# A change to a kernel

A Trainium2 kernel in raw Bass. Each change is traced through the code before it is run; then its result is given, and at the end why.

## The inputs

From the reference program:

~~~python
D_MODEL = 1024
BATCH = 1
SEQ = 1024
DEPTH = 2
DEC_BATCH = 8
DEC_SEQ = 1
PAST_LEN = 2048
PAGE_SIZE = 128
N_A = (DEPTH + 1) // 2
N_B = DEPTH - N_A
A_HEADS = 4
A_INNER = D_MODEL
A_HDIM = A_INNER // A_HEADS
CONV_W = 4
A_CHUNK = 128
B_GROUPS = ((128, 1), (512, 4), (2048, 16))
N_GROUPS = len(B_GROUPS)
B_HEADS = 4
B_HDIM = D_MODEL // 8
B_WIDTH = B_HEADS * B_HDIM
B_BLOCK = 128
N_MEM = 256
M_HEADS = 4
M_HDIM = D_MODEL // 8
M_WIDTH = M_HEADS * M_HDIM
ROPE_THETA = 10000.0
EPS = 1e-6
A_IN = 3 * A_INNER + 2 * M_WIDTH
B_IN = N_GROUPS * B_WIDTH + B_WIDTH + 2 * M_WIDTH
KV_B = N_GROUPS * 2 * B_WIDTH
kernel_name = 'yoco_mlstm_dilated_attn_step'
~~~

The reference program's inputs, by name, type and shape:

~~~text
x_prompt: float32 [1, 1024, 1024]
x_sample: float32 [8, 1, 1024]
mem_prompt: float32 [1, 256, 1024]
state_conv: float32 [1, 8, 3, 1024]
state_C: float32 [1, 8, 4, 256, 256]
state_n: float32 [1, 8, 4, 256]
state_m: float32 [1, 8, 4]
cache_win0: float32 [8, 128, 2, 4, 128]
cache_win1: float32 [8, 512, 2, 4, 128]
cache_win2: float32 [8, 2048, 2, 4, 128]
cache_mem_kv: float32 [2, 8, 256, 2, 4, 128]
g_pre: float32 [2, 1024]
g_post: float32 [2, 1024]
w_in_a: float32 [1, 1024, 4096]
conv_w_a: float32 [1, 4, 1024]
conv_b_a: float32 [1, 1024]
w_q_a: float32 [1, 4, 256, 256]
w_k_a: float32 [1, 4, 256, 256]
w_v_a: float32 [1, 4, 256, 256]
w_if_a: float32 [1, 3072, 8]
b_if_a: float32 [1, 8]
g_hn_a: float32 [1, 1024]
skip_a: float32 [1, 1024]
w_out_a: float32 [1, 1536, 1024]
g_kv: float32 [1024]
w_kv_b: float32 [1024, 3072]
w_in_b: float32 [1, 1024, 3072]
w_out_b: float32 [1, 1024, 1024]
w_mkv: float32 [2, 1024, 1024]
~~~

## The kernel

This version passes the check below. Parts that the changes do not touch are left out, as marked.

~~~python
import itertools
from contextlib import ExitStack
import concourse.bass as bass
from concourse import mybir
F32 = mybir.dt.float32
BF16 = mybir.dt.bfloat16
ALU = mybir.AluOpType
ACT = mybir.ActivationFunctionType
AX = mybir.AxisListType
P = 128
T = 1024
NS = 8
W = T + NS
# ... lines 14 to 16 left out
H = 4
HP = H * NS
CH = 128
NCH = T // CH
NMEM = 256
# ... lines 22 to 24 left out
NEG = -1e30
ROW_STATE, ROW_CW, ROW_CB, ROW_GPRE, ROW_GPOST, ROW_GHN, ROW_SKIP, ROW_GKV, NROW = 0, 24, 28, 29, 31, 33, 34, 35, 36
C_ID, C_ONE, C_AVG_D, C_AVG_H, C_CAUSAL, C_SEL = 0, 128, 256, 384, 512, 640
# ... lines 28 to 31 left out
        self.sem, self.n = sem, 0
    def up(self, by=1):
        self.n += by
        return self.sem
def build(nc, a, o):
    with ExitStack() as ctx:
# ... lines 38 to 40 left out
        def sig(name):
            if name not in signals:
                signals[name] = Signal(ctx.enter_context(nc.semaphore(name)))
            return signals[name]
        HT = sb("HT", [P, KT * W])
        BIG = sb("BIG", [P, 24 * W])
        WT = 1040
        WK = sb("WK", [P, 8 * WT])
        SLOT = 1536
        NSLOT = 3
        RING = sb("RING", [P, NSLOT * SLOT])
        TRIG = sb("TRIG", [P, 2 * W])
        CST = sb("CST", [P, C_END])
        VEC = sb("VEC", [P, KT, NROW])
        XTRA = sb("XTRA", [P, NCH * 3 * CH])
# ... lines 56 to 59 left out
        SM = sb("SM", [P, 660])
        PS = ctx.enter_context(nc.psum_tensor("PS", [P, 8, 512], F32))
# ... lines 62 to 71 left out
        ident = CST[:, C_ID:C_ID + P]
# ... lines 73 to 87 left out
        SN, TMP32, WK32, NN32 = (XTRA[64:96, at:at + 256] for at in (768, 1024, 1280, 1536))
# ... lines 89 to 93 left out
        MPV = SM[0:H, 120:129]
# ... lines 95 to 97 left out
        CQ = SM[:, 228:292].rearrange("p (v i) -> p v i", v=2)
# ... lines 99 to 186 left out
        ITEM = {it["name"]: n for n, it in enumerate(items)}
        job_done = sig("job_done")
        job_read = {"act": sig("job_read_by_act"), "dve": sig("job_read_by_dve")}
        def slot_of(name):
            return 3 * (JOB[name] % 2)
# ... lines 192 to 197 left out
        def read_of(name):
            r, n = read_count(JOB[name])
            return job_read[r].sem, n
# ... lines 201 to 208 left out
        for n, it in enumerate(items):
# ... lines 210 to 219 left out
        def load_item(sp, name):
# ... lines 221 to 224 left out
            at = (n % NSLOT) * SLOT
# ... lines 226 to 233 left out
        def scale_item(pool, name):
# ... lines 235 to 237 left out
            at = (n % NSLOT) * SLOT
# ... lines 239 to 241 left out
        def ring(name):
            at = (ITEM[name] % NSLOT) * SLOT
# ... lines 244 to 266 left out
        def xt0(kt, lo=0, hi=W):
# ... lines 268 to 353 left out
        def stage0_act(act):
# ... lines 355 to 357 left out
            own = sig("xt_copied")
            own2 = sig("memkv_read")
            def memory_out(l):
                act.wait_ge(sig("memkv_steps").sem, KT * (l + 1))
                for nt in range(2):
                    at = 22 * W if l == 0 else 0
# ... lines 364 to 483 left out
        def stage1_act(act):
# ... lines 485 to 547 left out
            act.dma_start(o["conv_p"][0, 0], UR[0:3, :]).then_inc(sig("conv_saved").sem, 16)
            act.dma_start(o["conv_s"][0, :, 2, :], UR[3:11, :]).then_inc(sig("conv_saved").sem, 16)
            nc.scalar.activation(VS, tiles[:, 4:6, :, T:W], ACT.Copy).then_inc(sig("v_cols").up(), 1)
            act.wait_ge(job_done.sem, done("rows_s"))
            s = slot_of("rows_s")
            nc.scalar.activation(QKVN[:, 0:512], PS[0:HP, s, :], ACT.Copy)
            nc.scalar.activation(QKVN[:, 512:768], PS[0:HP, s + 1, 0:256], ACT.Copy).then_inc(job_read["act"].up(), 1)
# ... lines 555 to 557 left out
        def stage1_dve(dve):
            for j in range(8):
                dve.wait_ge(*read_of(f"u{j}"))
# ... lines 561 to 571 left out
                nc.vector.tensor_scalar(x[:, T:W], new, cw[3], vec(ROW_CB, j), ALU.mult, ALU.add).then_inc(step.up(), 1)
# ... lines 573 to 583 left out
            dve.wait_ge(*read_of("gates"))
            dve.wait_ge(sig("gate_act").sem, 3)
            nc.vector.memset(MPV[:, 0:1], 0.0)
            nc.vector.scalar_tensor_tensor(out=row(1), in0=row(1), scalar=0.0, in1=row(2), op0=ALU.min,
                                           op1=ALU.subtract).then_inc(step.up(), 1)
            dve.wait_ge(step.sem, step.n)
            nc.vector.tensor_copy(SM[0:H, 344:352], row(1, T, W)).then_inc(sig("sample_gates_ready").up(), 1)
            nc.vector.tensor_copy(SM[0:H, 352:360], row(0, T, W)).then_inc(sig("sample_gates_ready").up(), 1)
# ... lines 592 to 598 left out
            nc.vector.tensor_tensor(row(4, 0, T), row(0, 0, T), row(3, 0, T), ALU.subtract).then_inc(sig("a_rows_ready").up(), 1)
            dve.wait_ge(sig("a_rows_ready").sem, sig("a_rows_ready").n)
            for c in range(NCH):
                end = (c + 1) * CH
                nc.vector.tensor_tensor_scan(row(5, c * CH, end), ones[0:H, :], row(4, c * CH, end),
                                             MPV[:, c:c + 1], ALU.mult, ALU.max).then_inc(step.up(), 1)
                dve.wait_ge(step.sem, step.n)
                nc.vector.tensor_tensor(MPV[:, c + 1:c + 2], row(5, end - 1, end), row(3, end - 1, end),
                                        ALU.add).then_inc(step.up(), 1)
                dve.wait_ge(step.sem, step.n)
            m = row(5, 0, T).rearrange("h (c t) -> h c t", c=NCH)
            nc.vector.tensor_scalar(RR[:, :, 0, :], m, -1.0, None, ALU.mult).then_inc(step.up(), 1)
            dve.wait_ge(step.sem, step.n)
            mp = MPV[:, 0:NCH].unsqueeze(2).to_broadcast([H, NCH, CH])
            nc.vector.tensor_tensor(RR[:, :, 1, :], RR[:, :, 0, :], mp, ALU.add)
            nc.vector.tensor_tensor(
                RR[:, :, 2, :], RR[:, :, 0, :], row(3, 0, T).rearrange("h (c t) -> h c t", c=NCH), ALU.subtract).then_inc(sig("rows_ready").up(), 1)
        s_out = sig("outputs_stored")
        CV = 260
        CT = WK[:, 0:2 * H * CV].rearrange("p (h k n) -> p h k n", h=H, k=2)
        BS = WK[:, 2080:5152].rearrange("p (b h x t) -> p b h x t", b=3, h=H, x=2)
        VA = WK[:, 5152:5672].rearrange("p (b n) -> p b n", b=2)
        KW = WK[:, 5672:6184].rearrange("p (b n) -> p b n", b=2)
        DD = WK[:, 6184:6440].rearrange("p (b n) -> p b n", b=2)
# ... lines 623 to 630 stand in the diff
            return BIG[:, at:at + 2 * W].rearrange("p (k n) -> p k n", k=2)[:, :, c * CH:(c + 1) * CH]
        def stage2_sp(sp):
            sp.wait_ge(sig("rows_exp").sem, 1)
# ... lines 634 to 636 left out
            for c in range(NCH):
                if c >= 3:
                    sp.wait_ge(sig("ct_done").sem, H * (c - 2))
# ... lines 640 to 645 stand in the diff
                if c == 0:
                    pool.wait_ge(s_zero.sem, 7)
                row = BS[:, c % 3, :, 0, :]
                nc.gpsimd.tensor_tensor(row, row, causal.unsqueeze(1).to_broadcast([P, H, CH]),
                                        ALU.add).then_inc(sig("rows_masked").up(), 1)
        def stage2_pe(pe):
            pe.wait_ge(*read_of("o0_1"))
            pe.wait_ge(sig("rows_exp").sem, 1)
            for c in range(NCH):
                last = nc.tensor.transpose(PS[:, 5, c * H:(c + 1) * H], RR[:, c, 2, :], ident[0:H, 0:H])
            last.then_inc(sig("floor_turned").up(), 1)
            for n in range(NU + 2):
                if n < NU:
# ... lines 659 to 667 left out
                        pe.wait_ge(sig("kw_ready").sem, n - 1)
                    for kt in range(2):
                        nc.tensor.transpose(PS[:, 2 + n % 2, 256 + kt * P:256 + (kt + 1) * P], v[:, kt, :], ident)
# ... lines 671 to 676 stand in the diff
                    pe.wait_ge(sig("hn_ready").sem, w + 1)
                    for e in range(2):
                        last = nc.tensor.transpose(PS[:, 6 + e, 384:512], HN[:, w % 2, e * P:(e + 1) * P], ident)
                    last.then_inc(sig("h_turned").up(), 1)
                if 1 <= n <= NU:
# ... lines 682 to 689 left out
                    if c > 0:
                        for kt in range(2):
                            last = nc.tensor.matmul(out, QD[:, b, kt, :], CT[:, h, kt, 0:257],
# ... lines 693 to 695 left out
                    if u >= 1:
                        pe.wait_ge(sig("h_copied").sem, u)
                        pe.wait_ge(sig("ct_done").sem, u)
# ... lines 699 to 701 left out
                    last.then_inc(sig("update_done").up(), 1)
        def stage2_act(act):
            act.wait_ge(sig("floor_turned").sem, 1)
            nc.scalar.activation(FLOOR.rearrange("p c h -> p (c h)"), PS[:, 5, 0:NU],
# ... lines 706 to 711 stand in the diff
                    if n >= 2:
                        act.wait_ge(sig("update_done").sem, n - 1)
                    nc.scalar.activation(VA[:, b, 0:256], PS[:, 2 + b, 256:512], ACT.Copy).then_inc(sig("va_ready").up(), 1)
                if n >= 2:
                    w = n - 2
                    act.wait_ge(sig("h_turned").sem, w + 1)
                    nc.scalar.activation(qk_view(w % H, 0, w // H), PS[:, 6:8, 384:512],
                                         ACT.Copy).then_inc(sig("h_copied").up(), 1)
                if n < NU:
# ... lines 721 to 727 left out
                    nc.scalar.activation(KW[:, b, :], PS[:, 2 + b, 0:256], ACT.Copy,
                                         scale=DD[:, b, P - 1:P]).then_inc(sig("kw_ready").up(), 1)
                if 1 <= n <= NU:
# ... lines 731 to 734 left out
                    nc.scalar.activation(HN[:, u % 2, :], PS[:, 4 + u % 2, 0:256], ACT.Copy,
                                         scale=DEN[:, u % 2, 1:2]).then_inc(sig("hn_ready").up(), 1)
        def stage2_dve(dve):
# ... lines 738 to 741 left out
            dve.wait_ge(sig("conv_saved").sem, 32)
            for n in range(NU + 1):
                if n < NU:
                    c, h, b = n // H, n % H, n % 2
                    if h == 0:
                        dve.wait_ge(sig(f"rows{c % 3}_broadcast").sem, 16 * (c // 3 + 1))
                    if n >= 2:
                        dve.wait_ge(sig("num_done").sem, n - 1)
                    nc.vector.tensor_tensor(QD[:, b], qk_view(h, 0, c),
                                            BS[:, c % 3, h, 1, :].unsqueeze(1).to_broadcast([P, 2, CH]), ALU.mult)
                    dve.wait_ge(sig("scores_done").sem, n + 1)
# ... lines 753 to 758 stand in the diff
                    den, inv = PS[:, 4 + b, 256:257], DEN[:, b, 0:1]
                    dve.wait_ge(sig("num_done").sem, u + 1)
                    if u == 0:
                        dve.wait_ge(sig("floor_ready").sem, 1)
                    nc.vector.scalar_tensor_tensor(out=inv, in0=den, scalar=-1.0, in1=FLOOR[:, c, h:h + 1],
# ... lines 764 to 769 left out
                    nc.vector.reciprocal(DEN[:, b, 1:2], inv).then_inc(sig("den_ready").up(), 1)
                    dve.wait_ge(sig("update_done").sem, u + 1)
                    for kt in range(2):
                        new = PS[:, 6 + kt, 0:257]
                        if c == 0:
                            last = nc.vector.tensor_copy(CT[:, h, kt, 0:257], new)
                        else:
                            last = nc.vector.scalar_tensor_tensor(out=CT[:, h, kt, 0:257], in0=CT[:, h, kt, 0:257],
# ... lines 778 to 815 stand in the diff
            for name in ("o0_0", "o0_1", "zg0_0"):
                load_item(sp, name)
            sp.wait_ge(sig("sample_gates_ready").sem, 2)
            sp.dma_start(sg_d.rearrange("x h b -> h x b"), SM[0:H, 344:360].rearrange("h (x b) -> h x b", x=2))\
                .then_inc(sig("gates_saved").sem, 16)
            sp.wait_ge(sig("gates_saved").sem, 16)
            for x in range(2):
                sp.dma_start(SC32[:, 1 + x:2 + x], sg_d[x].rearrange("h (b a) -> (h b) a", a=1))\
                    .then_inc(sig("pair_inputs").sem, 16)
            for h in range(H):
                rows = slice(64 + h * NS, 64 + (h + 1) * NS)
# ... lines 827 to 862 stand in the diff
        def pair_scalars_sp(sp):
            sp.wait_ge(sig("pair_scalars").sem, 1)
            back = sig("pair_saved").sem
            sp.dma_start(qw_d[:, 0:256], QKVN[:, 0:256]).then_inc(back, 16)
            sp.dma_start(qw_d[:, 256:512], WK32).then_inc(back, 16)
# ... lines 868 to 908 stand in the diff
                c = CTP[:, buf, vt * 256:(vt + 1) * 256]
                last = nc.vector.scalar_tensor_tensor(out=c, in0=QWP[:, buf, 256:512], scalar=VS[:, vt, h, b:b + 1],
# ... lines 911 to 933 stand in the diff
        def average(pe, name, h, summed):
            pe.wait_ge(*slot_free(name))
            pe.wait_ge(sig(summed).sem, h + 1)
            for b in range(3):
                last = nc.tensor.matmul(PS[:, slot_of(name) + b, 0:SEG], avg_h,
                                        big(h * 6 + 2, b * SEG, (b + 1) * SEG), start=True, stop=True)
            last.then_inc(job_done.up(), 1)
        def stage3_pe(pe):
            for h in range(H):
                if h > 0:
                    pe_proj(pe, f"o{h}_0", ht)
# ... lines 945 to 950 stand in the diff
        def head3_pe(pe, h):
            if h == 0:
                average(pe, "mean3", 3, "values_summed")
            if h == 1:
                average(pe, "var3", 3, "squares_summed")
        def squares_act(act, h):
            act.wait_ge(*read_of(f"mean{h}"))
            nc.scalar.activation(BIG[:, (h * 6 + 2) * W:(h * 6 + 4) * W], hq(h),
                                 ACT.Square).then_inc(sig("squares").up(), 1)
        def root(act, h):
# ... lines 961 to 964 left out
            act.wait_ge(*read_of(f"var{h}"))
            nc.scalar.activation(wk(7), wk(7), ACT.Exp, scale=-0.5).then_inc(sig("head_root").up(), 1)
        def head3_act(act, h):
            if h == 0:
                squares_act(act, 3)
# ... lines 970 to 977 stand in the diff
                    pair_act(act, next(pairs))
            decay(2)
            for h in range(H):
# ... lines 981 to 986 stand in the diff
                        decay(2)
                    squares_act(act, h - 1)
                for e in range(2):
# ... lines 990 to 996 left out
        def stage3_dve(dve):
            def finish(h):
                dve.wait_ge(sig("head_root").sem, h + 1)
                dve.wait_ge(sig(f"xc_pair{h % 2}").sem, 32 * (h // 2 + 1))
                for e in range(2):
# ... lines 1002 to 1005 left out
                    nc.vector.scalar_tensor_tensor(out=x, in0=wk(2 * (h % 2) + e),
                                                   scalar=vec(ROW_SKIP, j), in1=x,
                                                   op0=ALU.mult, op1=ALU.add).then_inc(step.up(), 1)
                    dve.wait_ge(step.sem, step.n)
                dve.wait_ge(*read_of(f"zg{h}_1"))
                nc.vector.tensor_tensor(hq(h), hq(h), BIG[:, (h * 6 + 4) * W:(h * 6 + 6) * W],
                                        ALU.mult).then_inc(sig("y_ready").up(), 1)
            def sum_squares(h):
                dve.wait_ge(sig("squares").sem, h + 1)
                nc.vector.tensor_tensor(big(h * 6 + 2), big(h * 6 + 2), big(h * 6 + 3),
                                        ALU.add).then_inc(sig("squares_summed").up(), 1)
            def center(h):
                dve.wait_ge(job_done.sem, done(f"mean{h}"))
                for e in range(2):
                    last = nc.vector.tensor_tensor(seg3(big(h * 6 + e)), seg3(big(h * 6 + e)), slot3(f"mean{h}"),
# ... lines 1021 to 1028 stand in the diff
                for i in range(4):
                    pair_dve(dve, h * NS + i)
                if h > 0:
                    center(h - 1)
# ... lines 1033 to 1039 left out
                c1, c2 = (COEF[:, pairs, x].unsqueeze(1).to_broadcast([P, 2, NS]) for x in range(2))
# ... lines 1041 to 1044 left out
                nc.vector.tensor_tensor(t0, CQ[:, :, pairs], c1, ALU.mult)
                nc.vector.tensor_tensor(t1, v, c2, ALU.mult).then_inc(step.up(), 1)
                dve.wait_ge(step.sem, step.n)
                nc.vector.tensor_tensor(
                    hq(h).rearrange("p (v w) -> p v w", v=2)[:, :, T:W], t0, t1, ALU.add).then_inc(sig("hs_sample").up(), 1)
                dve.wait_ge(sig("hs_sample").sem, sig("hs_sample").n)
                dve.wait_ge(*read_of(f"o{h}_1"))
                gate = TRIG[:, 0:2 * W] if h == 0 else BIG[:, (h * 6 + 2) * W:(h * 6 + 4) * W]
                nc.vector.tensor_tensor(hq(h), hq(h), gate, ALU.mult).then_inc(sig("gated").up(), 1)
                dve.wait_ge(sig("gated").sem, sig("gated").n)
                nc.vector.tensor_tensor(big(h * 6 + 2), big(h * 6), big(h * 6 + 1),
                                        ALU.add).then_inc(sig("values_summed").up(), 1)
# ... lines 1057 to 1064 left out
        def attend_pe(pe, name):
            c = ATT[name]
            for i in range(10):
# ... lines 1068 to 1080 left out
                if i >= 2:
# ... lines 1082 to 1086 left out
                    for h in range(H):
                        for t in range(n):
                            at = h * nk + t * P
# ... lines 1090 to 1092 left out
                if 1 <= i < 9:
# ... lines 1094 to 1097 left out
                    for h in range(H):
                        if h % 2 == 0:
                            pe.wait_ge(sig("probs_scaled").sem, 2 * w + 1 + h // 2)
                        for t in range(n):
                            at = (h % 2) * nk + t * P
# ... lines 1103 to 1130 left out
        def attend_dve(dve, name, between=lambda i: None):
            c = ATT[name]
            negmax, total, inv = c["stat"][0], c["stat"][1], c["stat"][2]
            for i in range(10):
                u = c["base"] + i
                if 1 <= i < 9:
                    w, nk = u - 1, c["nk"](i - 1)
                    for half in range(2):
                        at = 4 * (i - 1) + 2 * half
# ... lines 1140 to 1146 left out
                if i < 8:
# ... lines 1148 to 1150 left out
                    own = sig("max_ready")
# ... lines 1152 to 1164 left out
        def samples(name, nt, base, key, value, query, tiles, queries, prods, misc, free, new=None, bank=None,
                    scale=SCALE, by_tile=False):
            m = {}
            at = 0
# ... lines 1169 to 1185 left out
        def sample_load(sp, name, n):
            c = SMP[name]
            n_u = c["nt"] * NS
            s, v, buf = tile_count(c, n)
# ... lines 1190 to 1207 left out
        def samples_pool(pool, name, units):
            c = SMP[name]
            for n in units:
                s, v, buf = tile_count(c, n)
# ... lines 1212 to 1306 left out
        def sample_values_pe(pe, name, n):
# ... lines 1308 to 1314 left out
            sem, v, buf = tile_count(c, n_u + n)
            pe.wait_ge(sem.sem, v)
            for h in range(H):
                at = t * HP + h * NS + b
# ... lines 1319 to 1352 left out
        def memory_jobs(x, l, q_tile, z_tile, w0):
            def pe_part(pe, after_qm=lambda h: None, before=lambda name: None):
# ... lines 1355 to 1366 left out
                for h in range(H):
                    for t in range(2):
                        at = (h % 2) * NMEM + t * P
# ... lines 1370 to 1374 left out
            def act_part(act, after_qm=lambda h: None):
# ... lines 1376 to 1384 left out
                for h in range(H):
# ... lines 1386 to 1388 left out
                    if h == 0:
                        act.wait_ge(job_done.sem, done(f"qs{x}"))
                        rows = TRIG[0:HP, 1100:1100 + P]
# ... lines 1392 to 1415 left out
        def load_memory_kv(sp, l, dst=MKV):
# ... lines 1417 to 1437 left out
        def xt5(kt, lo=0, hi=W):
# ... lines 1439 to 1557 left out
        CLASSES = (1, 4, 8)
# ... lines 1559 to 1614 left out
        def stat_of(a, s):
            i, pair = s // 2, s % 2
# ... lines 1617 to 1637 left out
        def output_rows(g, i):
            w, rows = block_of(g, i, merge_d.rearrange("(j r) g n -> g r j n", r=CLASSES[g])[g])
            return w[rows]
        def turned_v(g, h, i):
            x, rows = block_of(g, i, [natural(big(v_tile(h), 0, T), CLASSES[g])[:, :, r] for r in range(CLASSES[g])])
# ... lines 1643 to 1645 left out
        samples("D", 3, 16, key=lambda b, t: wins[t][b, :, 0, :], value=lambda b, t: wins[t][b, :, 1, :],
                query=lambda b, t: qs_d[2 + t].rearrange("(h b) d -> b h d", b=NS)[b],
                tiles=FREE[0:4], queries=FREE[4:6], prods=FREE[6:8], misc=XTRA[:, 1696:3072], free=None,
# ... lines 1649 to 1654 left out
        def xt7(kt, lo=0, hi=W):
            return big(8 + kt, lo, hi)
        def store_rows(sp, g, i):
            if i not in OWN[g]:
                return
            kn = OWN[g].index(i)
# ... lines 1661 to 1666 left out
        def load_merge(sp, c):
            if c >= 3:
                sp.wait_ge(sig("merged_turned").sem, c - 2)
            sp.dma_start(MERGE[c % 3], merge_d[c * P:(c + 1) * P]).then_inc(sig(f"merge{c % 3}_loaded").sem, 16)
# ... lines 1671 to 1677 stand in the diff
            for n in range(2):
                sp.dma_start(MASKF[n:P:2, M_PAIR:M_END], a["c_masks"][64 * n:64 * (n + 1), M_PAIR:M_END])\
                    .then_inc(sig("layer_b_constants").sem, 16)
            values = iter(range(3 * NS, 6 * NS))
            b_units = iter(range(4 * NS))
            for x in range(NSEG):
# ... lines 1684 to 1695 left out
                if x == SHARES:
                    for n in range(3):
                        sp.wait_ge(*out_stored(2, (6, 7, 5)[n]))
                    for g in range(3):
                        sp.dma_start(STATS[:, :, g, :], merge_d.rearrange("(c p) g n -> p c g n", p=P)[:, :, g, 512:520],
                                     allow_slow_non_contiguous=True).then_inc(sig("stats_loaded").sem, 16)
# ... lines 1702 to 1727 left out
        def move(pool, name):
# ... lines 1729 to 1740 left out
            nc.gpsimd.tensor_tensor(perm(dst[:, 0:T], d), natural(big(tmp, 0, T), d),
                                    natural(big(tmp + 1, 0, T), d), ALU.add).then_inc(sig("rotated").up(), 1)
# ... lines 1743 to 1789 left out
        def memory_keys_pe(pe):
            pe.wait_ge(sig("memory_loaded").sem, 32)
            pe.wait_ge(sig("small_read").sem, 2)
            for h in range(H):
                for t in range(2):
                    at = (h % 2) * NMEM + t * P
                    last = nc.tensor.transpose(PS[:, 3 + h // 2, at:at + P], MKV_B[:, t, h * P:(h + 1) * P], ident)
            last.then_inc(sig("memory_keys_turned").up(), 1)
        def step_pe(pe, g, s):
            u = unit(g, s)
            if s < 16:
                i, pair = s // 2, s % 2
# ... lines 1802 to 1837 left out
            if s >= 2:
                w, i, pair = u - 2, (s - 2) // 2, s % 2
# ... lines 1840 to 1985 left out
        def step_act(act, g, s):
# ... lines 1987 to 2001 left out
            if 1 <= s <= 16:
# ... lines 2003 to 2006 left out
                nc.scalar.activation(PROB_T[:, w % 2, 0:2 * nk], PS[:, 5, 0:2 * nk],
                                     ACT.Copy).then_inc(sig("turned_copied").up(), 1)
        def segment_act(act, x):
# ... lines 2010 to 2029 left out
            nc.scalar.activation(big(tile, b * SEG, (b + 1) * SEG), PS[:, b, 0:SEG],
                                 ACT.Copy).then_inc(sig("segments_read_by_act").up(), 1)
        def merged_act(act, c):
            act.wait_ge(sig(f"merge{c % 3}_loaded").sem, 16 * (c // 3 + 1))
# ... lines 2034 to 2039 left out
        def layer_b_act(act):
            for x in range(NSEG + 1):
# ... lines 2042 to 2045 left out
                if x == TURN_MKV:
                    act.wait_ge(sig("memory_keys_turned").sem, 1)
                    act.wait_ge(*count("out_ready", unit(2, 16)))
                    nc.scalar.activation(MKT_B.rearrange("p (b n) -> p b n", b=2), PS[:, 3:5, :],
                                         ACT.Copy, scale=SCALE).then_inc(sig("memory_keys_ready").up(), 1)
                if x == QUERY_B:
                    act.wait_ge(sig("query_rows_turned").sem, 4)
                    nc.scalar.activation(ROWS_B, PS[0:HP, 5, 0:P], ACT.Copy).then_inc(sig("query_rows_read").up(), 1)
# ... lines 2054 to 2059 left out
                if x == SHARES + 1:
# ... lines 2061 to 2063 left out
                    nc.scalar.activation(BIG[:, 4 * W:8 * W], BIG[:, 4 * W:8 * W],
# ... lines 2065 to 2071 left out
                if x == first_seg("qmB3") + 2:
                    act.wait_ge(*seg_read(x))
                    nc.scalar.activation(HSS.rearrange("p (h b) -> p h b", h=H),
                                         cols4(16, 1, T, W), ACT.Copy).then_inc(sig("query_cols").up(), 1)
            samples_act(act, "B")
            act.wait_ge(*seg_read(NSEG - 1))
            nc.scalar.activation(BIG[:, 20 * W:24 * W], BIG[:, 20 * W:24 * W], ACT.Silu).then_inc(sig("tables_applied").up(), 1)
            samples_turned_act(act, "B")
            out_act(act, "B", 1)
            for t in range(9):
                n = P if t < 8 else NS
# ... lines 2083 to 2089 stand in the diff
                                     PS[0:n, s:s + 2, :], ACT.Copy).then_inc(job_read["act"].up(), 1)
# ... lines 2091 to 2098 stand in the diff
        def step_dve(dve, g, s):
            u = unit(g, s)
            if s < 16:
                i, nk = s // 2, nk_of(g, s // 2)
# ... lines 2103 to 2108 left out
            if g == 3 and s < 16:
                dve.wait_ge(*count("probs_ready", u + 1))
                inv = INV[:, 2 * s:2 * s + 2]
                nc.vector.reciprocal(inv, total).then_inc(step.up(), 1)
# ... lines 2113 to 2117 left out
            if s >= 2:
                w, i, pair = u - 2, (s - 2) // 2, s % 2
                ps = PS[:, 6 + w % 2, 0:2 * P]
                dve.wait_ge(*count("out_ready", w + 1))
                if g < 3:
                    ins = nc.vector.tensor_copy(OUTR[:, i % 3, 2 * P * pair:2 * P * (pair + 1)], ps)
# ... lines 2124 to 2143 left out
        def shares_dve(dve):
            def do(ins):
                ins.then_inc(step.up(), 1)
                dve.wait_ge(step.sem, step.n)
# ... lines 2148 to 2157 left out
            for g in range(3):
                ins = nc.vector.tensor_tensor(total[:, :, g, :], total[:, :, g, :], SHARE[:, :, g, :], ALU.mult)
# ... lines 2160 to 2163 left out
            for g in range(3):
                ins = nc.vector.tensor_tensor(SHARE[:, :, g, :], SHARE[:, :, g, :], top, ALU.mult)
# ... lines 2166 to 2185 left out
        def layer_b_dve(dve):
            def do(ins):
                ins.then_inc(step.up(), 1)
                dve.wait_ge(step.sem, step.n)
            def windows_out(ps):
# ... lines 2191 to 2194 left out
                for g in range(3):
                    p_new = m["turned"][:, (3 + g) * HP:(4 + g) * HP]
                    do(nc.vector.tensor_tensor(t, p_new, KVS[:, g, 1, :], ALU.mult))
                    ins = nc.vector.tensor_tensor(y, y, t, ALU.add)
# ... lines 2199 to 2239 left out
        with nc.Block() as block:
            @block.sync
            def _(sp):
# ... lines 2243 to 2245 left out
                stage2_sp(sp)
                stage2_end_sp(sp)
                stage3_sp(sp)
# ... lines 2249 to 2258 stand in the diff
            def _(pool):
                stage0_pool(pool)
                stage2_pool(pool)
                stage3_pool(pool)
                stage4_pool(pool)
# ... lines 2264 to 2303 left out
def constants():
# ... lines 2305 to 2313 left out
    own = np.where(j <= i, 0.0, NEG)
    pair = np.where((j <= i) & (i // 64 == j // 64), 0.0, NEG)
# ... lines 2316 to 2339 left out
~~~

## The check

Each version is built for the chip and then run in the instruction-level simulator with its race detector on. The run must end, and the outputs must be finite and agree with the reference within bounds. A version can fail by a data race, a semaphore race, a deadlock, NaN or inf, wrong values, a read of memory that it has not written, or a refusal by the build. The simulator fills memory that was never written with NaN and refuses most reads of bytes that still belong to an earlier tile.

## Change 1, to the kernel above

~~~diff
--- before.py
+++ after.py
@@ -623,8 +623,8 @@
         SCT = WK[:, 6440:6696].rearrange("p (b n) -> p b n", b=2)
         QD = WK[:, 6696:7208].rearrange("p (b k n) -> p b k n", b=2, k=2)
         HN = WK[:, 7208:7720].rearrange("p (b n) -> p b n", b=2)
-        FLOOR = SM[:, 132:164].rearrange("p (c h) -> p c h", h=H)
-        DEN = SM[:, 164:168].rearrange("p (b x) -> p b x", b=2)
+        FLOOR = SM[:, 360:392].rearrange("p (c h) -> p c h", h=H)
+        DEN = SM[:, 392:396].rearrange("p (b x) -> p b x", b=2)
         NU = NCH * H
         def qk_view(h, x, c):
             at = (h * 6 + 2 * x) * W
@@ -640,6 +640,11 @@
                 sp.dma_start(BS[:, c % 3].rearrange("p h x t -> p (h x t)"),
                              rr_d[c].rearrange("h x t -> (h x t)").partition_broadcast(P))\
                     .then_inc(sig(f"rows{c % 3}_broadcast").sem, 16)
+                if c == 3:
+                    pair_scalars_sp(sp)
+            sp.wait_ge(sig("states_saved").sem, 128)
+            for i in range(3):
+                pair_load(sp, i)
         def stage2_pool(pool):
             for c in range(NCH):
                 pool.wait_ge(sig(f"rows{c % 3}_broadcast").sem, 16 * (c // 3 + 1))
@@ -671,6 +676,9 @@
                     for kt in range(2):
                         last = nc.tensor.transpose(PS[:, 2 + n % 2, kt * P:(kt + 1) * P], k[:, kt, :], ident)
                     last.then_inc(sig("kv_turned").up(), 1)
+                if n == NU + 1:
+                    for h in range(2):
+                        state_turn_pe(pe, h)
                 if n >= 2:
                     w = n - 2
                     pe.wait_ge(sig("ct_done").sem, w + 1)
@@ -706,6 +714,8 @@
                                  ACT.Copy).then_inc(sig("floor_ready").up(), 1)
             for n in range(NU + 2):
                 b = n % 2
+                if n == 8:
+                    pair_scalars_act(act)
                 if n < NU:
                     c, h = n // H, n % H
                     act.wait_ge(sig("kv_turned").sem, n + 1)
@@ -753,6 +763,8 @@
                     dve.wait_ge(sig("d_ready").sem, n + 1)
                     nc.vector.tensor_tensor(SCT[:, b, :], PS[:, b, 0:CH], DD[:, b, :],
                                             ALU.mult).then_inc(sig("sc_ready").up(), 1)
+                if n in (6, 10):
+                    pair_scalars_dve(dve, (6, 10).index(n))
                 if n >= 1:
                     u = n - 1
                     c, h, b = u // H, u % H, u % 2
@@ -778,38 +790,38 @@
                                                                   scalar=BS[:, c % 3, h, 1, CH - 1:CH], in1=new,
                                                                   op0=ALU.mult, op1=ALU.add)
                     last.then_inc(sig("ct_done").up(), 1)
-        CO = WK[:, 3072:4096 + 1024].rearrange("p (b n) -> p b n", b=2)
+        CO = BIG[:, 20 * W:20 * W + 2048].rearrange("p (h n) -> p h n", h=H)
+        def state_bank(h):
+            return 3 - slot_of("zg0_0") + h if h < 2 else 4 + h
+        def state_turn_pe(pe, h):
+            pe.wait_ge(sig("ct_done").sem, NU - H + h + 1)
+            for vt in range(2):
+                for kt in range(2):
+                    last = nc.tensor.transpose(PS[:, state_bank(h), vt * 256 + kt * P:vt * 256 + (kt + 1) * P],
+                                               CT[:, h, kt, vt * P:(vt + 1) * P], ident)
+            last.then_inc(sig("c_turned").up(), 1)
         def stage2_end_pe(pe):
-            pe.wait_ge(sig("ct_done").sem, NU)
-            for h in range(H):
-                if h >= 2:
-                    pe.wait_ge(sig("c_copied").sem, h - 1)
-                for vt in range(2):
-                    for kt in range(2):
-                        last = nc.tensor.transpose(PS[:, 2 * (h % 2), vt * 256 + kt * P:vt * 256 + (kt + 1) * P],
-                                                   CT[:, h, kt, vt * P:(vt + 1) * P], ident)
-                last.then_inc(sig("c_turned").up(), 1)
-            pe.wait_ge(sig("c_copied").sem, H)
+            pe.wait_ge(sig("h_copied").sem, NU)
+            for h in range(2, H):
+                state_turn_pe(pe, h)
         def stage2_end_act(act):
-            own = sig("c_copied")
             for h in range(H):
                 act.wait_ge(sig("c_turned").sem, h + 1)
-                if h >= 2:
-                    act.wait_ge(sig(f"rows{h % 2}_out").sem, 16)
-                nc.scalar.activation(CO[:, h % 2, 0:512], PS[:, 2 * (h % 2), :], ACT.Copy).then_inc(own.up(), 1)
-                act.wait_ge(own.sem, own.n)
+                nc.scalar.activation(CO[:, h, :], PS[:, state_bank(h), :], ACT.Copy).then_inc(sig("c_copied").up(), 1)
+            for h in range(H):
+                act.wait_ge(sig("c_copied").sem, h + 1)
                 act.dma_start(o["C_p"][0, 0, h].rearrange("(v p) k -> p v k", p=P),
-                              CO[:, h % 2, 0:512].rearrange("p (v k) -> p v k", v=2))\
-                    .then_inc(sig(f"rows{h % 2}_out").sem, 16)
+                              CO[:, h, :].rearrange("p (v k) -> p v k", v=2)).then_inc(sig("states_saved").sem, 16)
         def stage2_end_sp(sp):
             sp.wait_ge(sig("ct_done").sem, NU)
             for h in range(H):
                 for kt in range(2):
                     sp.dma_start(o["n_p"][0, 0, h, kt * P:(kt + 1) * P].rearrange("(p a) -> p a", a=1),
-                                 CT[:, h, kt, 256:257]).then_inc(sig("n_saved").sem, 16)
-            sp.dma_start(o["m_p"].rearrange("a b h -> h (a b)"), MPV[:, NCH:NCH + 1]).then_inc(sig("n_saved").sem, 16)
-        CTP, QWP, PRP = (WK[:, 4 * WT + at:4 * WT + at + 1024].rearrange("p (b n) -> p b n", b=2)
-                         for at in (0, 1024, 2048))
+                                 CT[:, h, kt, 256:257]).then_inc(sig("states_saved").sem, 16)
+            sp.dma_start(o["m_p"].rearrange("a b h -> h (a b)"), MPV[:, NCH:NCH + 1]).then_inc(sig("states_saved").sem, 16)
+        CTP, QWP = (XTRA[:, :].rearrange("p (b n) -> p b n", b=3)[:, :, at:at + 512] for at in (0, 512))
+        PRP = WK[:, 4 * WT:4 * WT + 1024].rearrange("p (b n) -> p b n", b=2)
+        STATES = 128 + 16 * (2 * H + 1) + 16 * H
         def hq(h):
             return BIG[:, h * 6 * W:(h * 6 + 2) * W]
         def gates_sp(sp):
@@ -827,36 +839,38 @@
                 sp.dma_start(XTRA[rows, 768:1024], a["state_n"][0, :, h, :]).then_inc(sig("pair_inputs").sem, 16)
                 sp.dma_start(XTRA[rows, 1792:1793], a["state_m"][0, :, h:h + 1],
                              allow_slow_non_contiguous=True).then_inc(sig("pair_inputs").sem, 16)
-        def pair_scalars_dve(dve):
+        def pair_scalars_dve(dve, part):
             def col(i, n=1):
                 return SC32[:, i:i + n]
             def do(ins):
                 ins.then_inc(step.up(), 1)
                 dve.wait_ge(step.sem, step.n)
-            dve.wait_ge(*read_of("rows_s"))
-            dve.wait_ge(sig("pair_inputs").sem, 16 * 10)
             q, k = QKVN[:, 0:256], QKVN[:, 256:512]
-            do(nc.vector.tensor_tensor(col(3), col(1), col(0), ALU.add))
-            do(nc.vector.tensor_tensor(col(4), col(3), col(2), ALU.max))
-            nc.vector.tensor_tensor(col(5), col(3), col(4), ALU.subtract)
-            nc.vector.tensor_tensor(col(6), col(2), col(4), ALU.subtract)
-            nc.vector.tensor_scalar(col(7), col(4), -1.0, None, ALU.mult).then_inc(sig("pair_exp_args").up(), 1)
-            nc.vector.tensor_tensor_reduce(TMP32, q, k, 1.0, 0.0, ALU.mult, ALU.add, col(8))
-            do(nc.vector.tensor_tensor_reduce(NN32, q, SN, 1.0, 0.0, ALU.mult, ALU.add, col(9)))
-            dve.wait_ge(sig("pair_exp").sem, 1)
-            do(nc.vector.tensor_tensor(col(10), col(8), col(6), ALU.mult))
-            do(nc.vector.scalar_tensor_tensor(out=col(11), in0=col(9), scalar=col(5), in1=col(10), op0=ALU.mult,
-                                              op1=ALU.add))
-            do(nc.vector.scalar_tensor_tensor(out=col(12), in0=col(11), scalar=-1.0, in1=col(7), op0=ALU.mult,
-                                              op1=ALU.max))
-            do(nc.vector.tensor_tensor(col(12), col(11), col(12), ALU.max))
-            do(nc.vector.reciprocal(col(12), col(12)))
-            nc.vector.tensor_tensor(col(13), col(5), col(12), ALU.mult)
-            nc.vector.tensor_tensor(col(14), col(10), col(12), ALU.mult)
-            nc.vector.tensor_copy(col(15), col(5))
-            do(nc.vector.tensor_scalar(WK32, k, col(6), None, ALU.mult))
-            nc.vector.scalar_tensor_tensor(out=NN32, in0=SN, scalar=col(5), in1=WK32,
-                                           op0=ALU.mult, op1=ALU.add).then_inc(sig("pair_scalars").up(), 1)
+            if part == 0:
+                dve.wait_ge(*read_of("rows_s"))
+                dve.wait_ge(sig("pair_inputs").sem, 16 * 10)
+                do(nc.vector.tensor_tensor(col(3), col(1), col(0), ALU.add))
+                do(nc.vector.tensor_tensor(col(4), col(3), col(2), ALU.max))
+                nc.vector.tensor_tensor(col(5), col(3), col(4), ALU.subtract)
+                nc.vector.tensor_tensor(col(6), col(2), col(4), ALU.subtract)
+                nc.vector.tensor_scalar(col(7), col(4), -1.0, None, ALU.mult).then_inc(sig("pair_exp_args").up(), 1)
+                nc.vector.tensor_tensor_reduce(TMP32, q, k, 1.0, 0.0, ALU.mult, ALU.add, col(8))
+                do(nc.vector.tensor_tensor_reduce(NN32, q, SN, 1.0, 0.0, ALU.mult, ALU.add, col(9)))
+            else:
+                dve.wait_ge(sig("pair_exp").sem, 1)
+                do(nc.vector.tensor_tensor(col(10), col(8), col(6), ALU.mult))
+                do(nc.vector.scalar_tensor_tensor(out=col(11), in0=col(9), scalar=col(5), in1=col(10), op0=ALU.mult,
+                                                  op1=ALU.add))
+                do(nc.vector.scalar_tensor_tensor(out=col(12), in0=col(11), scalar=-1.0, in1=col(7), op0=ALU.mult,
+                                                  op1=ALU.max))
+                do(nc.vector.tensor_tensor(col(12), col(11), col(12), ALU.max))
+                do(nc.vector.reciprocal(col(12), col(12)))
+                nc.vector.tensor_tensor(col(13), col(5), col(12), ALU.mult)
+                nc.vector.tensor_tensor(col(14), col(10), col(12), ALU.mult)
+                nc.vector.tensor_copy(col(15), col(5))
+                do(nc.vector.tensor_scalar(WK32, k, col(6), None, ALU.mult))
+                nc.vector.scalar_tensor_tensor(out=NN32, in0=SN, scalar=col(5), in1=WK32,
+                                               op0=ALU.mult, op1=ALU.add).then_inc(sig("pair_scalars").up(), 1)
         def pair_scalars_act(act):
             act.wait_ge(sig("pair_exp_args").sem, 1)
             nc.scalar.activation(SC32[:, 5:8], SC32[:, 5:8], ACT.Exp).then_inc(sig("pair_exp").up(), 1)
@@ -868,41 +882,45 @@
             sp.dma_start(cf_d, SC32[:, 13:16]).then_inc(back, 16)
             for h in range(H):
                 rows = slice(64 + h * NS, 64 + (h + 1) * NS)
-                sp.dma_start(o["n_s"][0, :, h, :], XTRA[rows, 1536:1792]).then_inc(sig("nm_saved").sem, 16)
+                sp.dma_start(o["n_s"][0, :, h, :], XTRA[rows, 1536:1792]).then_inc(sig("states_saved").sem, 16)
                 sp.dma_start(o["m_s"][0, :, h:h + 1], XTRA[rows, 1796:1797],
-                             allow_slow_non_contiguous=True).then_inc(sig("nm_saved").sem, 16)
+                             allow_slow_non_contiguous=True).then_inc(sig("states_saved").sem, 16)
             sp.wait_ge(sig("pair_saved").sem, 48)
             sp.dma_start(COEF, cf_d.rearrange("i k -> (i k)").partition_broadcast(P)
-                         .rearrange("p (i k) -> p i k", k=3)).then_inc(sig("coef_loaded").sem, 16)
+                         .rearrange("p (i k) -> p i k", k=3)).then_inc(sig("pair_inputs").sem, 16)
+        def pairs_stored(i):
+            return sig(f"rows{i % 3}_out").sem, 16 * (i // 3 + 1)
         def pair_load(sp, i):
-            h, b, buf = i // NS, i % NS, i % 2
-            if i >= 2:
-                sp.wait_ge(sig(f"rows{buf}_out").sem, 32 + 16 * (i // 2))
+            h, b, buf = i // NS, i % NS, i % 3
+            if i >= 3:
+                sp.wait_ge(*pairs_stored(i - 3))
             s = sig(f"pair{buf}_loaded").sem
             sp.dma_start(CTP[:, buf, :].rearrange("p (v k) -> p v k", v=2),
                          a["state_C"][0, b, h].rearrange("(v p) k -> p v k", p=P)).then_inc(s, 16)
             sp.dma_start(QWP[:, buf, :], qw_d[i].partition_broadcast(P)).then_inc(s, 16)
         def pair_store(sp, i):
-            h, b, buf = i // NS, i % NS, i % 2
+            h, b, buf = i // NS, i % NS, i % 3
             sp.wait_ge(sig("pair_done").sem, i + 1)
             sp.dma_start(o["C_s"][0, b, h].rearrange("(v p) k -> p v k", p=P),
                          CTP[:, buf, :].rearrange("p (v k) -> p v k", v=2)).then_inc(sig(f"rows{buf}_out").sem, 16)
         def pair_pool(pool, i):
-            buf = i % 2
-            pool.wait_ge(sig(f"pair{buf}_loaded").sem, 32 * (i // 2 + 1))
+            buf = i % 3
+            pool.wait_ge(sig(f"pair{buf}_loaded").sem, 32 * (i // 3 + 1))
             if i >= 2:
                 pool.wait_ge(sig("cq_done").sem, i - 1)
-            v2 = lambda x: x[:, buf, :].rearrange("p (v k) -> p v k", v=2)
+            else:
+                pool.wait_ge(sig("update_done").sem, NU)
             nc.gpsimd.tensor_tensor(
-                v2(PRP), v2(CTP), QWP[:, buf, 0:256].unsqueeze(1).to_broadcast([P, 2, 256]), ALU.mult).then_inc(sig("prod_done").up(), 1)
+                PRP[:, i % 2, :].rearrange("p (v k) -> p v k", v=2), CTP[:, buf, :].rearrange("p (v k) -> p v k", v=2),
+                QWP[:, buf, 0:256].unsqueeze(1).to_broadcast([P, 2, 256]), ALU.mult).then_inc(sig("prod_done").up(), 1)
         def pair_act(act, i):
             act.wait_ge(sig("prod_done").sem, i + 1)
-            nc.scalar.activation(CTP[:, i % 2, :], CTP[:, i % 2, :], ACT.Copy,
+            nc.scalar.activation(CTP[:, i % 3, :], CTP[:, i % 3, :], ACT.Copy,
                                  scale=COEF[:, i, 2:3]).then_inc(sig("c_decayed").up(), 1)
         def pair_dve(dve, i):
-            h, b, buf = i // NS, i % NS, i % 2
+            h, b, buf = i // NS, i % NS, i % 3
             dve.wait_ge(sig("prod_done").sem, i + 1)
-            nc.vector.tensor_reduce(CQ[:, :, i:i + 1], PRP[:, buf, :].rearrange(
+            nc.vector.tensor_reduce(CQ[:, :, i:i + 1], PRP[:, i % 2, :].rearrange(
                 "p (v k) -> p v k", v=2), AX.X, ALU.add).then_inc(sig("cq_done").up(), 1)
             dve.wait_ge(sig("c_decayed").sem, i + 1)
             for vt in range(2):
@@ -911,23 +929,18 @@
                                                       in1=c, op0=ALU.mult, op1=ALU.add)
             last.then_inc(sig("pair_done").up(), 1)
         def stage3_sp(sp):
-            pair_scalars_sp(sp)
+            sp.wait_ge(sig("c_copied").sem, H)
+            sp.wait_ge(sig("states_saved").sem, 128 + 16 * (2 * H + 1))
             for i in range(H * NS):
                 h = i // NS
-                if i == 0:
-                    sp.wait_ge(sig("n_saved").sem, 16 * 9)
-                    sp.wait_ge(sig("rows0_out").sem, 32)
-                    sp.wait_ge(sig("rows1_out").sem, 32)
-                if i >= 2:
-                    pair_store(sp, i - 2)
-                pair_load(sp, i)
+                pair_store(sp, i)
+                if 1 <= i < H * NS - 2:
+                    pair_load(sp, i + 2)
                 if i % NS == NS - 2:
                     if h >= 2:
                         sp.wait_ge(sig("y_ready").sem, h - 1)
                     for e in range(2):
                         sp.dma_start(wk(2 * (h % 2) + e), xc_d[2 * h + e]).then_inc(sig(f"xc_pair{h % 2}").up(16), 16)
-            for i in (30, 31):
-                pair_store(sp, i)
         def stage3_pool(pool):
             for i in range(H * NS):
                 pair_pool(pool, i)
@@ -945,6 +958,8 @@
                     pe_proj(pe, f"o{h}_1", ht)
                     average(pe, f"mean{h - 1}", h - 1, "values_summed")
                 pe_proj(pe, f"zg{h}_0", ht)
+                if h == 0:
+                    pe.wait_ge(sig("c_copied").sem, H)
                 if h > 0:
                     average(pe, f"var{h - 1}", h - 1, "squares_summed")
                 pe_proj(pe, f"zg{h}_1", ht)
@@ -970,8 +985,7 @@
             if h == 1:
                 root(act, 3)
         def stage3_act(act):
-            pair_scalars_act(act)
-            act.wait_ge(sig("coef_loaded").sem, 16)
+            act.wait_ge(sig("pair_inputs").sem, 16 * 11)
             pairs = iter(range(H * NS))
             def decay(n):
                 for _ in range(n):
@@ -981,6 +995,8 @@
                 if h > 0:
                     for e in range(2):
                         act.wait_ge(job_done.sem, done(f"o{h}_{e}"))
+                        if h == H - 1 and e == 0:
+                            act.wait_ge(sig("states_saved").sem, STATES)
                         nc.scalar.activation(seg3(big(h * 6 + 2 + e)), slot3(f"o{h}_{e}"),
                                              ACT.Sigmoid).then_inc(job_read["act"].up(), 1)
                         load_ahead(act, f"o{h}_{e}")
@@ -1021,8 +1037,7 @@
                                                    ALU.subtract)
                 last.then_inc(job_read["dve"].up(), 1)
                 sum_squares(h)
-            pair_scalars_dve(dve)
-            dve.wait_ge(sig("coef_loaded").sem, 16)
+            dve.wait_ge(sig("pair_inputs").sem, 16 * 11)
             dve.wait_ge(sig("v_cols").sem, 1)
             dve.wait_ge(sig("h_copied").sem, NU)
             for h in range(H):
@@ -1671,7 +1686,8 @@
         def layer_b_sp(sp):
             for n in TILES[:3]:
                 load_item(sp, n)
-            sp.wait_ge(sig("nm_saved").sem, 16 * 8)
+            for i in range(H * NS - 3, H * NS):
+                sp.wait_ge(*pairs_stored(i))
             sp.wait_ge(sig("sample_out_read").sem, 1)
             sp.dma_start(TRIG[:, :], a["c_trig"]).then_inc(sig("layer_b_constants").sem, 16)
             sp.dma_start(MASKF[:, 0:M_PAIR], a["c_masks"][:, 0:M_PAIR]).then_inc(sig("layer_b_constants").sem, 16)
@@ -2083,7 +2099,7 @@
                 name = f"yt{t}"
                 act.wait_ge(job_done.sem, done(name))
                 if t >= 2:
-                    act.wait_ge(sig(f"rows{t % 2}_out").sem, 288 + 16 * (t // 2))
+                    act.wait_ge(sig(f"rows{t % 2}_out").sem, 176 + 16 * (t // 2))
                 s = slot_of(name)
                 row = WK[0:n, (t % 2) * WT:(t % 2) * WT + D]
                 nc.scalar.activation(row.rearrange("p (b n) -> p b n", b=2),
@@ -2091,8 +2107,8 @@
                 act.wait_ge(*read_of(name))
                 dst = o["y_prompt"][0, t * P:(t + 1) * P, :] if t < 8 else o["y_sample"].rearrange("b t d -> (b t) d")
                 act.dma_start(dst, row).then_inc(sig(f"rows{t % 2}_out").sem, 16)
-            act.wait_ge(sig("rows0_out").sem, 288 + 16 * 5)
-            act.wait_ge(sig("rows1_out").sem, 288 + 16 * 4)
+            act.wait_ge(sig("rows0_out").sem, 176 + 16 * 5)
+            act.wait_ge(sig("rows1_out").sem, 176 + 16 * 4)
             act.wait_ge(sig("new_rows_saved").sem, 16 * 24)
             for kn in last_two(2):
                 act.wait_ge(*kn_stored(2, kn))
@@ -2249,10 +2265,10 @@
                 stage4_sp(sp)
                 stage5_sp(sp)
                 layer_b_sp(sp)
-                sp.wait_ge(sig("n_saved").sem, 16 * 9)
+                sp.wait_ge(sig("rows2_out").sem, 160)
                 sp.wait_ge(s_out.sem, 16)
                 sp.wait_ge(sig("x1_saved").sem, 128)
-                sp.wait_ge(sig("nm_saved").sem, 128)
+                sp.wait_ge(sig("states_saved").sem, STATES)
                 sp.wait_ge(sig("memkv_saved").sem, 64)
                 sp.wait_ge(sig("conv_saved").sem, 32)
             @block.gpsimd
~~~

### Trace

1. Hunks in order.
- FLOOR and DEN move in SM from 132:168 to 360:396.
- stage2_sp: `pair_scalars_sp` after broadcast 3, then a wait of `states_saved` at 128, then three `pair_load`s.
- stage2_pe: `state_turn_pe` for h 0 and 1 at n = 33.
- stage2_act: `pair_scalars_act` at n = 8. stage2_dve: `pair_scalars_dve` parts at n = 6 and n = 10.
- CO becomes four buffers in BIG from 20W. State banks become 3 - slot + h, then 6 and 7. CTP and QWP become three buffers in XTRA. PRP moves to WK 4160:5184.
- `n_saved`, `nm_saved` and the C_p part of `rows*_out` merge into `states_saved`. `coef_loaded` merges into `pair_inputs`.
- Pair loads, stores, pool, act and dve go to i % 3. stage3 waits change. The constant 288 becomes 176, and final waits are rewritten.

2. Does the early scalar work deadlock? DVE at n = 6 passes `scores_done` 7 and `d_ready` 7, which act gives at its own n = 6, then raises `pair_exp_args`. Act waits for it at n = 8. DVE at n = 10 waits for `pair_exp`; it has already needed `d_ready` 11, so act is past n = 8. SP at c = 3 waits for `ct_done` 4 and then for `pair_scalars`, which needs broadcasts 0 to 2 only (n = 10 is c = 2). Broadcast 4 then needs `ct_done` 8. No cycle appears.

3. PSUM for the new transposes. `slot_of` gives 0 or 3, so banks are 3, 4 or 0, 1. At n = 33 PE has issued the update of unit 31 and passed the n = 32 wait `hn_ready` 31, so bank 4 (unit 30) has been read. Bank 3 (unit 31) is read by the VA and KW copies, whose results the unit 31 update consumes; the exact waits in 682–701 are left out. Banks 0 and 1 are read for SCT before the numerator matmuls. Heads 2 and 3 use banks 6 and 7: `state_turn_pe` itself asks only for `ct_done` 31 for h = 2 while unit 31 reads bank 6, but PE has passed `pe.wait_ge(sig("ct_done").sem, w + 1)` with w = 31, that is 32, and also `h_copied` 32. Ordered.

4. CO spans 20640 to 22688, inside tiles 20 and 21, the k of head 3. Its PE readers precede `c_turned`. The next printed writer is the sigmoid for h = 3, behind `act.wait_ge(sig("states_saved").sem, STATES)`. STATES = 128 + 144 + 64 = 336, exactly all increments: 8 + 9 + 4 DMAs of 16. That wait is sound.

5. PRP at 4160:5184. BS buffer 1 ends at 4128, and unit 31 (c = 7, buffer 1) reads its scalar at 2080 + 1024 + 768 + 128 + 127 = 4127. Buffer 2 was last used by c = 5, and PE's `ct_done` waits put that before `update_done` 32. VA's first 32 columns are free after the same count, on which pool waits. No overlap is live.

6. Pair counts. Buffers 0, 1 and 2 get 11, 11 and 10 stores: 176, 176 and 160, matching the constants. `pair_load(i + 2)` for i = 1 to 29 loads 3 to 31, each after store i - 1. Loads reach 32 * (i // 3 + 1). `pair_inputs` 160 on DVE precedes the coefficient DMA, which depends on DVE's part 1, so 160 and 176 each have one meaning.

7. FLOOR and DEN at 360:396 begin after the gates copy 344:360. Other SM names are left out, so this place cannot be settled from the print.

8. Now `states_saved`. Can the wait at 128 be met otherwise than by the eight n_s and m_s stores? They are issued by SP at c = 3:
`...XTRA[rows, 1536:1792]).then_inc(sig("states_saved").sem, 16)`.
Nothing waits for them until `sp.wait_ge(sig("states_saved").sem, 128)`, because `pair_saved` 48 counts other DMAs. Act issues its C_p stores with `.then_inc(sig("states_saved").sem, 16)` after `c_copied`. That chain needs `c_turned`, `ct_done` 32 and `h_copied` 32, and from SP only broadcast 7. Broadcast 7 is issued before the wait at 128. Thus no edge leads from SP's passing of 128 to act's increments.

9. Does the broadcast's completion imply the earlier n_s stores have landed, being on the same SP queue? The Trainium skill's DMA page (DMA: Bandwidth & Descriptors) says completion is not first in, first out per issuing engine and that two DMAs through one engine are not ordered; only the full count is a guarantee. So four of the eight stores (64) plus four C_p stores (64) also make 128. After the wait `pair_load(sp, 0)` to `pair_load(sp, 2)` write XTRA, including partitions 64:96 at columns 1536 to 1797, which n_s and m_s read. In usual timing the stores of c = 3 finish long before act gets there, but before its own stores act waits for none of their increments.

10. The second partial wait is closer in time. stage2_end_sp issues nine DMAs after `ct_done` 32, reading CT and MPV, while act issues four C_p stores shortly after. stage3_sp has
`sp.wait_ge(sig("c_copied").sem, H)` and
`sp.wait_ge(sig("states_saved").sem, 128 + 16 * (2 * H + 1))`, that is 272.
Total is 336. With 128 in from the first group, 272 is reached by nine n_p/m_p stores or by five of them plus four C_p stores. `c_copied` orders act's copies, and act's stores are issued on the far side of the same signal, concurrent with SP's wait. So different increments can meet it.

11. Does that wait protect anything? At i = 6 SP loads `wk(0)` and `wk(1)`, WK 0:1032 and 1040:2072, most of CT (2 * 4 * 260 = 2080). `pair_store` waits on `pair_done`, which counts none of the n_p stores. The 272 count is the only wait on their own increments before that. The same page warns that two DMAs in flight sharing one semaphore can let a threshold pass before the earlier has landed. The removed `n_saved` and `nm_saved` each counted one group alone.

12. Is there another edge hidden in between? PE, act and DVE wait on SP in stage 2 only through the `rows*_broadcast` signals and the coefficient DMA, all before the wait at 128. Act's wait on `pair_inputs` 176 comes in stage3_act, after its stores. So the suspicion stands in both places.

13. Weighing. Banks, CO, PRP, counts and waits between engines hold on the printed lines. The faults are the shared `states_saved`: SP's threshold of 128, then 272, can be met by act's C_p increments. The ambiguity of the wait comes first, and values would probably be right on the usual schedule. The forecast is a semaphore race reported on `states_saved`, with a pass left possible if the detector accepts the order that occurs.

Verdict before the run: it fails with a semaphore race (chance of passing: 22 in 100).

### Result

The version failed with a semaphore race.

~~~text
SemaphoreRace: Activation (I-2163) increments semaphore 131:states_saved from 224 to 240 and is not ordered after SP (I-188)'s wait for it >= 128, which can be met by SP (I-169) (incremented it to 16), SP (I-170) (incremented it to 32), SP (I-171) (incremented it to 48), SP (I-172) (incremented it to 64), SP (I-173) (incremented it to 80), SP (I-174) (incremented it to 96), SP (I-175) (incremented it to 112), SP (I-176) (incremented it to 128) and also by SP (I-170) (incremented it to 32), SP (I-171) (incremented it to 48), SP (I-172) (incremented it to 64), SP (I-173) (incremented it to 80), SP (I-174) (incremented it to 96), SP (I-175) (incremented it to 112), SP (I-176) (incremented it to 128) and this update: on hardware the wait may pass after either.
~~~

## Trying a fix

Step 8 found it: I-2163 is one of Activation's C_p stores, and SP's wait I-188 at 128 should count only I-169 to I-176. Step 10 covers 272. Activation must wait for SP's 272 before storing, curing both without another semaphore.

~~~diff
--- before.py
+++ after.py
@@ -809,4 +809,5 @@
                 act.wait_ge(sig("c_turned").sem, h + 1)
                 nc.scalar.activation(CO[:, h, :], PS[:, state_bank(h), :], ACT.Copy).then_inc(sig("c_copied").up(), 1)
+            act.wait_ge(sig("states_saved").sem, 128 + 16 * (2 * H + 1))
             for h in range(H):
                 act.wait_ge(sig("c_copied").sem, h + 1)
~~~

The C_p increments now follow all seventeen SP stores, so neither 128 nor 272 can be met by them; 336 still counts everything. SP needs only `ct_done` 32 to issue its last nine stores, and Activation has already raised `c_copied`, so no cycle forms. A second fault may have been hidden behind the first: the new places of `FLOOR`, `DEN` and the triple buffers partly rest on left-out lines. A pass is more likely than not. Chance of passing: 77 in 100.

The patched version passed the check.

The run confirms that the shared count is now unambiguous, at 128 and at 272; the patched version was not run on a chip. The patch cures the fault but gives up the overlap of the `C_p` stores with SP's nine. "Activation must wait" is too strong, since a separate semaphore would also do. "SP needs only `ct_done` 32" is false: `states_saved` 128 comes first. The check reported no other fault.

## Why change 1 failed

The deciding rule is the message's: an increment that a wait does not count must not be able to meet it. It is safe when ordered after the wait, or after the increments that the wait counted. Before the change, `nm_saved`, `n_saved` and `rows0_out`/`rows1_out` kept the groups apart.

The Trainium skill's DMA page says that DMAs of one issuing engine need not complete in order, and warns of passing early on a shared semaphore. `pair_load` of buffer 1 writes XTRA 1536:2048, which the `n_s` and `m_s` stores read. Change 1 was not run on hardware.

The trace in hindsight. The forecast was right. Steps 8 and 9 decided it: no edge from SP's wait at 128 to act's increments, and no wait before it on the eight stores' own increments.

Step 12 is false in "only through the `rows*_broadcast` signals and the coefficient DMA": DVE also waits at n = 6 for `pair_inputs` at 160, raised by loads SP issued earlier. Nor does any of the three wait on the coefficient DMA in stage 2: both printed waits for `pair_inputs` at 176 stand in stage 3. Step 8's "from SP only broadcast 7" leaves out the same `pair_inputs` wait at 160. The conclusion holds, since those loads precede the wait at 128 too.

The second place, step 10's 272, follows from the same sharing, though the message names only 128.

Step 7 stayed open on left-out SM names; step 3 rested partly on unseen waits, step 11 on an unprinted `wk`. The patched version keeps the moved FLOOR and DEN, which settles step 7 for the simulator.

To carry over. When a change merges several completion semaphores into one, check for each partial threshold whether every increment that its wait does not count, above all one issued by another engine, is ordered after that wait or after the increments that the wait counts.
